# A change to a kernel

A Trainium2 kernel in raw Bass. Each change is traced through the code before it is run; then its result is given, and at the end why.

## The inputs

From the reference program:

~~~python
D_MODEL = 1024
BATCH = 1
SEQ = 256
DEPTH = 1
DEC_BATCH = 8
DEC_SEQ = 8
PAST_LEN = 2048
PAGE_SIZE = 128
D_MIX = D_MODEL
CONV_W = D_MIX // 2
CONV_GROUPS = 8
CONV_K = 3
LRU_W = D_MIX - CONV_W
LRU_HEADS = 8
LRU_HEAD_DIM = LRU_W // LRU_HEADS
LRU_CONV_K = 4
LRU_C = 8.0
N_EXPERTS = 32
TOP_K = 4
D_FF = D_MODEL
SWIGLU_LIMIT = 7.0
SWIGLU_ALPHA = 1.702
MOE_BLOCK = 128
LN_EPS = 1e-5
RMS_EPS = 1e-6
DEEPNORM_ALPHA = (2.0 * DEPTH) ** 0.25
DEEPNORM_BETA = (8.0 * DEPTH) ** -0.25
IN_COLS = 3 * CONV_W + 2 * LRU_W
kernel_name = "hybrid_conv_rglru_moe_decoder_step"
~~~

The reference program's inputs, by name, type and shape:

~~~text
x_prompt: float32 [1, 256, 1024]
x_sample: float32 [8, 8, 1024]
state_conv_a: float32 [1, 8, 2, 512]
state_conv_b: float32 [1, 8, 3, 512]
state_lru_h: float32 [1, 8, 512]
w_in: float32 [1, 1024, 2560]
conv_a_w: float32 [1, 3, 512]
conv_b_w: float32 [1, 4, 512]
conv_b_b: float32 [1, 512]
lru_wa: float32 [1, 8, 64, 64]
lru_ba: float32 [1, 512]
lru_wi: float32 [1, 8, 64, 64]
lru_bi: float32 [1, 512]
lru_lambda: float32 [1, 512]
gn_a: float32 [1, 512]
gn_b: float32 [1, 512]
w_out: float32 [1, 1024, 1024]
ln1_g: float32 [1, 1024]
ln1_b: float32 [1, 1024]
router_w: float32 [1, 1024, 32]
router_b: float32 [1, 32]
exp_w_gate: float32 [1, 32, 1024, 1024]
exp_b_gate: float32 [1, 32, 1024]
exp_w_up: float32 [1, 32, 1024, 1024]
exp_b_up: float32 [1, 32, 1024]
exp_w_down: float32 [1, 32, 1024, 1024]
exp_b_down: float32 [1, 32, 1024]
ln2_g: float32 [1, 1024]
ln2_b: float32 [1, 1024]
~~~

## The kernel

This version passes the check below. Parts that the changes do not touch are left out, as marked.

~~~python
import math
from contextlib import ExitStack
import concourse.bass as bass
from concourse import mybir
P = 128
D = 1024
CH = D // P
SEQ = 256
NB, DS = 8, 8
T = SEQ + NB * DS
TILES = [(0, 128), (128, 128), (256, 64)]
CW = 512
CT = CW // P
# ... lines 14 to 18 left out
NE, TOPK = 32, 4
UT = 64
MAXU = NE + T * TOPK // UT
TABW = MAXU + 2
HALF = D // 2
SLOTW = 4 * D
NSLOT = 6
# ... lines 26 to 35 stand in the diff
CONV_BANKS = [(2, 3), (4, 5), (0, 0)]
LOGIT_BANKS = [1, 7, 3]
# ... lines 38 to 40 left out
NORM_ORDER = (0, 2, 1)
GI = 4 + 128
BIAS_AFTER = 20
LOOP_END = 27
def hybrid_layer(nc, a):
    fp32, bf16 = mybir.dt.float32, mybir.dt.bfloat16
    i32, u32 = mybir.dt.int32, mybir.dt.uint32
    ALU, ACT, AX = mybir.AluOpType, mybir.ActivationFunctionType, mybir.AxisListType
    with ExitStack() as ctx:
# ... lines 50 to 56 left out
        ln_g = late_pad[:, 3 * D:4 * D]
        xT = sb("xT", [P, CH, T])
        ident = sb("ident", [P, P])
        ones = sb("ones", [P, P])
# ... lines 61 to 63 left out
        four_ident = sb("four_ident", [P, NE])
# ... lines 65 to 69 left out
        spread = sb("spread", [P, 3, GI], bf16)
# ... lines 71 to 73 left out
        iota_e = sb("iota_e", [P, NE])
# ... lines 75 to 78 left out
        router_w = sb("router_w", [P, CH, NE])
        router_b = sb("router_b", [P, NE])
        ln_b = sb("ln_b", [P, D])
        stats = sb("stats", [P, 3, 12])
        mean_var = sb("mean_var", [P, 3, 2])
        rstd = sb("rstd", [P, 3])
        shift = sb("shift", [P, 3])
# ... lines 86 to 91 left out
        def carve(parts, *dims):
            n = math.prod(dims)
            v = area[0:parts, at[0]:at[0] + n]
            at[0] += n
            assert at[0] <= AREA, at[0]
            return v if len(dims) == 1 else v.rearrange("p (a b) -> p a b", b=dims[1])
# ... lines 98 to 102 left out
        mult = carve(P, CT, OW)
        gate_c = carve(P, CT, T)
        gl = carve(P, CT, T)
        tmp = carve(P, CT, OW)
        conv_a = mult
# ... lines 108 to 114 stand in the diff
        wi_bd = carve(P, CT, P)
        sq_sum = carve(P, 2, T)
        mixT = sb("mixT", [P, CH, T])
        rms = sb("rms", [P, 6])[:, :]
        states = sb("states", [P, CT, 64])[:, :, :]
# ... lines 120 to 123 left out
        place = sb("place", [P, 3, NE])[:, :, :]
        gate_of = sb("gate_of", [P, 3, NE])[:, :, :]
        gates_T = ln_b[:, HALF + HALF // 2:HALF + HALF // 2 + P + UT]
        down_bias = ln_b[:, 0:HALF]
        y_least = ln_b[:, HALF:HALF + HALF // 2].bitcast(bf16)
# ... lines 129 to 142 stand in the diff
        pos = carve(P, 3, NE)
        first_member = carve(P, 3, UT)
# ... lines 145 to 151 stand in the diff
        rests = [unit_area[:, 0:D], unit_area[:, D:2 * D]]
        xT_flat = xT[:, :, :].rearrange("p c t -> p (c t)")
        mixT_flat = mixT[:, :, :].rearrange("p c t -> p (c t)")
        x_parts = [xT_flat[:, k * HALF:(k + 1) * HALF].bitcast(bf16) for k in range(5)] + \
            [mixT_flat[:, k * HALF:(k + 1) * HALF].bitcast(bf16) for k in range(3)]
        x_rows = mixT_flat[:, 3 * HALF:4 * HALF]
        xTu = mixT_flat[:, 4 * HALF:5 * HALF]
        states_out = mixT_flat[0:OUTS, 0:CW]
        bias_raw = mixT_flat[0:3 * NE, 0:2 * D].rearrange("p (m n) -> p m n", m=2)
        chosen = sb("chosen", [P, 3, NE], bf16)
        bank = [ctx.enter_context(nc.psum_tensor(f"bank{i}", [P, 512], fp32)) for i in range(8)]
        S = {n: sem(n) for n in (
            "params_in gatew_in router_in ln1_in ln2_in "
            "ident_ok four_ok consts_ok pads_ok bd_zero hist_ok "
            "xt_psum xt_dve xt_act chan_psum chan_ok lam_dve lam_act lam_ok "
            "proj_done xl_ok gl_ok c_ok bank_dve plain_ok xc_ok gates_psum sig_ok gelu_in gelu_t ath_ok one_m mult_ok "
            "x_scaled h_ok sqb_ok rmsb_psum rmsb_in rmsb_ok yb_ok conv_ok gained_ok squared sqa_ok rmsa_psum rmsa_in rmsa_ok "
# ... lines 169 to 180 left out
        x_in, x1_ok, ln2_ok = ([sem(f"{n}{t}") for t in range(3)] for n in ("x_in", "x1_ok", "ln2_ok"))
# ... lines 182 to 197 left out
        def slot(s):
            return ring[:, s, :].rearrange("p (c n) -> p c n", n=D)
# ... lines 200 to 206 left out
        def _(sp):
# ... lines 208 to 210 left out
            for i, (g, s) in enumerate(IN_GROUPS[:3]):
                group = ring[:, s, :].rearrange("p (c n) -> p c n", n=CW)
                if i == 0:
                    for c in range(CH):
                        sp.dma_start(group[:, c, :], w_in_v[:, c, g * CW:(g + 1) * CW])\
# ... lines 216 to 222 stand in the diff
                for odd in range(2):
                    sp.dma_start(dst[64 * odd:64 * odd + 64, :, 64 * odd:64 * odd + 64],
# ... lines 225 to 231 left out
            sp.dma_start(router_w[:, :, :], a["router_w"][0].rearrange("(c p) e -> p c e", p=P))\
                .then_inc(S["router_in"], 16)
            sp.dma_start(router_b[:, :], a["router_b"].partition_broadcast(P).rearrange("p o n -> p (o n)"))\
                .then_inc(S["router_in"], 16)
# ... lines 236 to 243 left out
            sp.dma_start(slot(5), w_out_v[:, CT:CH, :]).then_inc(slot_loaded[5], 16)
            sp.wait_ge(S["proj_done"], 4 * CT)
            sp.dma_start(slot(3), w_out_v[:, 0:CT, :]).then_inc(slot_loaded[3], 16)
# ... lines 247 to 249 left out
            sp.wait_ge(S["states_ok"], 1)
            for s in range(3):
# ... lines 252 to 262 stand in the diff
                    .then_inc(S["down_bias_in"], 16)
            def pad_load(s, e, dst):
# ... lines 265 to 268 left out
                sp.sem_inc(S["sp_step"], 1)
                sp.dma_start(dst, slot_src(s, e)).then_inc(pad_loaded[s], 16)
# ... lines 271 to 300 left out
            for t, (t0, n) in enumerate(TILES):
                sp.wait_ge(ln2_ok[t], 1)
                dst = a["y_prompt"][0, t0:t0 + n, :] if t < 2 else a["y_sample"].rearrange("b s d -> (b s) d")
# ... lines 304 to 307 left out
        def _(pool):
            g = nc.gpsimd
            step = [0]
            def settle(ins):
                step[0] += 1
                ins.then_inc(S["pool_step"], 1)
                pool.wait_ge(S["pool_step"], step[0])
# ... lines 315 to 363 left out
            for j in range(CT):
                last = put_samples(j, OUT_SA, 2, cv_pad[:, j, samples], SEG - 2)
# ... lines 366 to 375 stand in the diff
            pool.wait_ge(S["low_zero"], 1)
            def move_pads(e, before, src, slots=NSLOT):
                used = pool.value_load(units_through[0:1, before], min_val=1, max_val=MAXU)
                freed = (half_used[0], S["gate_done"], half_used[1], S["up_done"], half_used[2], S["y_done"])
                for s in range(slots):
                    pool.wait_ge(pad_loaded[s], e * 16)
                    pool.wait_ge(freed[s], used)
                    pool.sem_inc(S["pool_step"], 1)
                    before_it = (s - 1) % NSLOT
                    pool.wait_ge(slot_loaded[before_it], (e - (s == 0)) * 16 + 16 * (PRIOR[before_it] + 1))
                    pool.sem_inc(S["pool_step"], 1)
# ... lines 387 to 397 left out
            for t in range(2):
                pool.wait_ge(S["ln2_scaled"], t + 1)
                g.tensor_tensor(result[:, t, :], result[:, t, :], ln2_b[:, :], ALU.add).then_inc(ln2_ok[t], 1)
        @block.scalar
        def _(act):
            s_ = nc.scalar
            step = [0]
            def settle(ins):
                step[0] += 1
                ins.then_inc(S["act_step"], 1)
                act.wait_ge(S["act_step"], step[0])
            for row, name, n in ((ROW_WA, "conv_a_w", 3), (ROW_WB, "conv_b_w", 4)):
                act.dma_start(params[row:row + n, :], a[name][0]).then_inc(S["params_in"], 16)
            for row, name in ((ROW_CB, "conv_b_b"), (ROW_BA, "lru_ba"), (ROW_BI, "lru_bi"), (ROW_LAM, "lru_lambda"),
                              (ROW_GA, "gn_a"), (ROW_GB, "gn_b")):
                act.dma_start(params[row:row + 1, :], a[name]).then_inc(S["params_in"], 16)
            act.dma_start(params[ROW_SA:ROW_SB, :], a["state_conv_a"][0].rearrange("b k c -> (b k) c"))\
# ... lines 415 to 421 stand in the diff
                    s_.copy(xT[:, 4:8, t * P:(t + 1) * P], bank[2 * t + 1][:, :].rearrange("p (c n) -> p c n", c=4))\
# ... lines 423 to 427 left out
            s_.activation(small[:, 1, :], small[:, 0, :], ACT.Exp, scale=-1.0).then_inc(S["lam_act"], 1)
            act.wait_ge(S["lam_dve"], 2)
            s_.activation(small[:, 3, :], small[:, 2, :], ACT.Ln).then_inc(S["lam_act"], 1)
            for j in range(CT):
                act.wait_ge(S["proj_done"], j + 1)
                s_.copy(xl_pad[:, j, HIST:S0], bank[FIRST_BANKS[j]][:, 0:SEQ])
                s_.copy(xl_pad[:, j, S0:FW].rearrange("p (b s) -> p b s", s=SEG)[:, :, HIST:SEG],
                        bank[FIRST_BANKS[j]][:, SEQ:T].rearrange("p (b s) -> p b s", s=DS)).then_inc(S["xl_ok"], 1)
            for j in range(CT):
                act.wait_ge(S["proj_done"], CT + j + 1)
                s_.copy(gl[:, j, :], bank[j][:, 0:T]).then_inc(S["gl_ok"], 1)
# ... lines 439 to 461 left out
            act.wait_ge(S["sqb_ok"], 1)
# ... lines 463 to 471 left out
            s_.activation(rms[0:UT, 2:3], rms[0:UT, 2:3], ACT.Sqrt).then_inc(S["rmsb_ok"], 1)
            act.wait_ge(S["plain_ok"], CT)
            s_.activation(tmp[:, :, 0:T], plain_a[:, :, 0:T], ACT.Square).then_inc(S["squared"], 1)
            act.wait_ge(S["rmsa_in"], 1)
            s_.activation(rms[:, 3:5], rms[:, 3:5], ACT.Sqrt)
            s_.activation(rms[0:UT, 5:6], rms[0:UT, 5:6], ACT.Sqrt).then_inc(S["rmsa_ok"], 1)
            def send_states():
                    act.wait_ge(S["states_psum"], 1)
                    s_.copy(states_out, bank[6][0:OUTS, :]).then_inc(S["states_sb"], 1)
                    act.wait_ge(S["states_sb"], 1)
                    for name, col, n in (("prompt_conv_a", OUT_PA, 2), ("prompt_conv_b", OUT_PB, 3),
                                         ("prompt_lru_h", OUT_PH, 1),
                                         ("sample_conv_a", OUT_SA, 16), ("sample_conv_b", OUT_SB, 24),
                                         ("sample_lru_h", OUT_SH, 8)):
                        dst = a[name][0]
# ... lines 487 to 532 stand in the diff
            act.wait_ge(S["xu_psum"], 1)
            s_.copy(xTu, bank[3][:, :]).then_inc(S["xu_ok"], 1)
            for t in range(2):
                act.wait_ge(S["rest_ok"], t + 1)
                s_.copy(x_parts[3 * t + 1], rests[t]).then_inc(S["mid_ok"], 1)
            act.wait_ge(S["rest_ok"], 3)
            s_.copy(x_parts[7][0:UT, :], rests[0][0:UT]).then_inc(S["mid_ok"], 1)
            s_.copy(x_parts[6][UT:P, :], rests[0][0:UT]).then_inc(S["mid_ok"], 1)
            act.wait_ge(S["banks_open"], 1)
            for t, (t0, n) in enumerate(TILES):
                for h_ in range(2):
                    s_.mul(sum_bank(t, h_), x[0:n, t, h_ * HALF:(h_ + 1) * HALF], ALPHA).then_inc(S["seeded"], 1)
# ... lines 545 to 554 left out
            def unit(u, more_to_come):
                act.wait_ge(S["gate_free"], u + 1)
                s_.activation(sig, bank[0][:, :], ACT.Sigmoid, scale=SWISH).then_inc(S["sig_done"], 1)
# ... lines 558 to 571 stand in the diff
                act.wait_ge(S["y_rest_ok"], u + 1)
                s_.copy(y_parts[1], bank[1][:, :]).then_inc(S["y_mid_ok"], 1)
# ... lines 574 to 576 left out
            for t, (t0, n) in enumerate(TILES):
                act.wait_ge(S["ln2_var"], t + 1)
                s_.activation(rstd[0:n, t:t + 1], rstd[0:n, t:t + 1], ACT.Sqrt).then_inc(S["ln2_rstd"], 1)
                if t < 2:
                    act.wait_ge(S["ln2_rstd"], t + 1)
                    act.wait_ge(S["ln2_centred"], t + 1)
                    s_.mul(result[:, t, :], result[:, t, :], rstd[:, t:t + 1]).then_inc(S["ln2_scaled"], 1)
        @block.vector
        def _(dve):
            v = nc.vector
            step = [0]
            def settle(ins):
                step[0] += 1
                ins.then_inc(S["dve_step"], 1)
                dve.wait_ge(S["dve_step"], step[0])
# ... lines 592 to 598 left out
            v.reduce_sum(four_ident[:, :], ident[:, :].rearrange("p (j e) -> p e j", e=NE), AX.X)\
                .then_inc(S["four_ok"], 1)
            for t in range(3):
                dve.wait_ge(S["xt_psum"], t + 1)
                if t < 2:
                    v.tensor_copy(xT[:, 0:4, t * P:(t + 1) * P], bank[2 * t][:, :].rearrange("p (c n) -> p c n", c=4))\
                        .then_inc(S["xt_dve"], 1)
                else:
# ... lines 607 to 613 stand in the diff
            ab, q, w, lnw, d, rec, res, extra = (small[:, i, :] for i in range(8))
            v.scalar_tensor_tensor(ab, lam, -1.0, lam, ALU.mult, ALU.max).then_inc(S["lam_dve"], 1)
            dve.wait_ge(S["lam_act"], 1)
            v.tensor_scalar(w, q, 1.0, None, ALU.add).then_inc(S["lam_dve"], 1)
# ... lines 618 to 650 left out
            v.tensor_copy(bias_sel[:, :], four_ident[0:3 * NE, 0:1].to_broadcast([3 * NE, UT])).then_inc(S["sel_ok"], 1)
            arg = tmp[:, :, 0:T]
            dve.wait_ge(S["gl_ok"], CT)
# ... lines 654 to 659 stand in the diff
                dve.wait_ge(S["proj_done"], 3 * CT + j + 1)
# ... lines 661 to 668 left out
            v.scalar_tensor_tensor(mult, tmp, 1.0, mult, ALU.add, ALU.mult).then_inc(S["one_m"], 1)
# ... lines 670 to 680 left out
            v.tensor_tensor_scan(h, decay.rearrange("p c w -> p (c w)"), drive.rearrange("p c w -> p (c w)"),
                                 0.0, ALU.mult, ALU.add).then_inc(S["h_ok"], 1)
# ... lines 683 to 719 left out
            def inv_rms_in(col, s):
# ... lines 721 to 724 left out
                v.reciprocal(rms[0:UT, col + 2:col + 3], rms[0:UT, col + 2:col + 3]).then_inc(S[s], 1)
            gated_a(0)
            gated_a(1)
            dve.wait_ge(S["rmsb_psum"], 1)
# ... lines 729 to 734 stand in the diff
                n = TILES[t][1]
                for h_ in range(2):
# ... lines 737 to 743 left out
            for t in range(3):
                dve.wait_ge(S["lru_psum"], t + 1)
# ... lines 746 to 749 left out
            dve.wait_ge(S["rmsa_ok"], 1)
# ... lines 751 to 769 stand in the diff
                dve.wait_ge(S["out_psum"], i + 1)
                dve.wait_ge(S["lru_left"], 3)
# ... lines 772 to 806 stand in the diff
                                           ALU.add, ALU.is_equal)
# ... lines 808 to 814 stand in the diff
                                   unit_steps[:, :].unsqueeze(1).to_broadcast([P, NE, T // UT - 1]), ALU.is_gt))
            settle(v.reduce_sum(n_more, more, AX.X))
            settle(v.tensor_tensor_scan(ends[:, 1:NE + 1], n_more, ones[:, 0:NE], 0.0, ALU.add, ALU.add))
            v.tensor_copy(units_through[:, :], ends[0:1, 1:NE + 1])
            v.tensor_scalar(last_unit[:, :], ends[0:1, NE:NE + 1], -1.0, None, ALU.add)
            v.tensor_scalar(ended, ends[:, 1:NE + 1], part_1[:, 0:1], None, ALU.is_lt)
# ... lines 821 to 841 stand in the diff
            settle(v.tensor_copy(gate_parts[:, :, :, 1], gate_rest))
            settle(v.tensor_tensor(gate_parts[:, :, :, 2], gate_rest, gate_parts[:, :, :, 1], ALU.subtract))
# ... lines 844 to 848 left out
            for t in range(2):
                dve.wait_ge(S["hi_ok"], t + 1)
                v.tensor_tensor(rests[t], x[:, t, :], x_parts[3 * t], ALU.subtract).then_inc(S["rest_ok"], 1)
            dve.wait_ge(S["rest_ok"], 2)
            dve.wait_ge(S["mid_ok"], 1)
            v.tensor_tensor(x_parts[2], rests[0], x_parts[1], ALU.subtract).then_inc(S["parts_ok"], 1)
# ... lines 855 to 860 left out
            v.tensor_tensor(x_parts[5], rests[1], x_parts[4], ALU.subtract).then_inc(S["parts_ok"], 1)
# ... lines 862 to 880 left out
                v.scalar_tensor_tensor(hid, bank[1][:, :], 1.0, hid, ALU.add, ALU.mult).then_inc(S["hid_ok"], 1)
# ... lines 882 to 899 left out
            for t, (t0, n) in enumerate(TILES):
# ... lines 901 to 903 left out
                for h_ in range(2):
                    cols = slice(h_ * HALF, (h_ + 1) * HALF)
# ... lines 906 to 910 left out
            v.scalar_tensor_tensor(result[0:n, t, :], result[0:n, t, :], rstd[0:n, t:t + 1], ln2_b[0:n, :],
                                   ALU.mult, ALU.add).then_inc(ln2_ok[t], 1)
        @block.tensor
        def _(pe):
            mm = nc.tensor.matmul
# ... lines 916 to 922 left out
                last.then_inc(S["xt_psum"], 1)
# ... lines 924 to 932 stand in the diff
                pe.wait_ge(S["xc_ok"], j + 1)
# ... lines 934 to 948 left out
            for c in range(CH):
                pe.wait_ge(arrived[c] if c < CH - 1 else slot_loaded[first_slot], 16)
# ... lines 951 to 958 left out
            for gi, (g, s) in enumerate(IN_GROUPS):
# ... lines 960 to 963 left out
                for j in range(CT):
# ... lines 965 to 975 left out
                    if gi == 2:
                        if j == 0:
                            pe.wait_ge(S["gatew_in"], 64)
# ... lines 979 to 984 stand in the diff
                sides = [(h_, c) for h_ in range(2) for c in range(CT)] if t < 2 else \
                    [(h_, c) for c in range(CT) for h_ in range(2)]
                for h_, c in sides:
                    out = bank[banks[h_]][0:n, :] if t < 2 else bank[banks[h_]][UT * h_:UT * h_ + UT, :]
                    last = mm(out, mixT[:, grp * CT + c, t0:t0 + n], slot(s)[:, c, h_ * 512:(h_ + 1) * 512],
                              start=c == 0, stop=c == CT - 1, skip_group_check=t == 2)
                return last
# ... lines 992 to 994 left out
            for t in range(3):
# ... lines 996 to 998 left out
                if t == 1:
# ... lines 1000 to 1056 stand in the diff
            for t, (t0, n) in enumerate(TILES):
                for t2 in range(t):
# ... lines 1059 to 1081 left out
            def transposed(b, src, s):
                for c in range(4):
                    last = nc.tensor.transpose(bank[b][:, c * P:(c + 1) * P],
                                               src.rearrange("p (k c) -> p c k", c=4)[:, c, :], ident[:, :])
                last.then_inc(S[s], 1)
            def open_bank(b):
                return mm(bank[b][:, :], ones_bf[0:3 * NE, :], bias_parts[:, 0, 0:HALF], start=True, stop=True)
# ... lines 1089 to 1094 stand in the diff
            mm(bank[0][0:1, 0:TABW], expert_col[0:TABW, :], ident[0:TABW, 0:TABW], start=True, stop=True)\
                .then_inc(S["expert_psum"], 1)
            open_bank(6).then_inc(S["banks_open"], 1)
            pe.wait_ge(S["rows_ok"], 1)
# ... lines 1099 to 1131 left out
            def gated_biases():
                pe.wait_ge(S["down_bias_in"], 64)
                for g, t, h_ in ((0, 0, 0), (1, 0, 1), (2, 1, 0), (3, 1, 1), (0, 2, 0), (1, 2, 1)):
                    rows = slice(g * NE, (g + 1) * NE)
                    cols = slice(0, P) if t < 2 else slice(P, P + UT)
                    mm(sum_bank(t, h_), gates_T[rows, cols], down_bias[rows, :],
                       start=False, stop=False, skip_group_check=True)
            def combine(u, final=False):
                pe.wait_ge(S["spread_ok"], u + 1)
# ... lines 1141 to 1149 left out
            def unit(u, e, results=None, more_to_come=True):
# ... lines 1151 to 1156 left out
                if more_to_come:
                    pe.wait_ge(S["gates_T_ok"], 1)
                    pe.wait_ge(S["parts_ok"], 3)
# ... lines 1160 to 1176 stand in the diff
                with pe.Fori(first, end) as before:
                    e = pe.value_load(unit_expert[0:1, bass.ds(before + 1, 1)], min_val=0, max_val=NE - 1)
                    pe.wait_ge(S["spread_ok"], before + 1)
# ... lines 1180 to 1186 left out
            pe.wait_ge(S["spread_ok"], n_last)
# ... lines 1188 to 1211 left out
~~~

## The check

Each version is built for the chip and then run in the instruction-level simulator with its race detector on. The run must end, and the outputs must be finite and agree with the reference within bounds. A version can fail by a data race, a semaphore race, a deadlock, NaN or inf, wrong values, a read of memory that it has not written, or a refusal by the build. The simulator fills memory that was never written with NaN and refuses most reads of bytes that still belong to an earlier tile. The race detector takes semaphore waits and drains, with what follows from them, as order. Queue order serves between TensorE's matmuls and transposes, except in the row-tile case below; on another engine it does not order a compute instruction's write after an earlier compute instruction's read, whatever the distance. It also counts as data races, when nothing orders them, two engines on one PSUM bank and 32-partition quadrant, reads included; two matmuls from different row tiles of one tiling mode into one bank and quadrant; and two Pool instructions in which different Q7 cores both read or both write the same 16 partitions, the cores being counted from each operand's start partition. A wait on an engine's compute instruction covers its earlier compute instructions. Most reads of SBUF or PSUM bytes last written under another tensor's name are refused, padding included.

## Change 1, to the kernel above

~~~diff
--- before.py
+++ after.py
@@ -26,10 +26,13 @@
 ALPHA = 2.0 ** 0.25
 LIMIT, SWISH = 7.0, 1.702
 LN_EPS, RMS_EPS = 1e-5, 1e-6
+BELOW, TAKEN = -3e38, 3e38
+X1_SHARES = (1, 2, 1)
 LRU_C = 8.0
 GELU_A, GELU_B = 0.044715, math.sqrt(2.0 / math.pi)
 ROW_WA, ROW_WB, ROW_CB, ROW_BA, ROW_BI, ROW_LAM, ROW_GA, ROW_GB = 0, 3, 7, 8, 9, 10, 11, 12
-ROW_SA, ROW_SB, ROW_H0, ROWS = 13, 29, 53, 61
+ROW_SA, ROW_SB, ROW_H0, ROW_LG, ROW_LB, ROWS = 13, 29, 53, 61, 63, 65
+CHAN = 68
 OUT_PA, OUT_PB, OUT_PH, OUT_SA, OUT_SB, OUT_SH, OUTS = 0, 2, 5, 6, 22, 46, 54
 IN_GROUPS = [(3, 3), (4, 4), (2, 5), (0, 3), (1, 4)]
 LRU_BANKS = [(4, 5), (6, 1), (0, 0)]
@@ -108,7 +111,7 @@
         conv_gained = drive
         plain_a = decay
         params = carve(ROWS, CW)
-        chan = carve(P, CT, 64)
+        chan = carve(P, CT, CHAN)
         lam8 = carve(P, 2, CT)
         small = carve(P, 8, CT)
         wa_bd = carve(P, CT, P)
@@ -129,14 +132,16 @@
         area, AREA = unit_area, 4 * HALF
         at[0] = 0
         logit_part = carve(P, 3, P)
-        logits = carve(P, 3, NE)
+        logits = carve(P, 3, NE + 8 - TOPK)
+        replaced = carve(P, 3, NE + 8 - TOPK)
         top_v = carve(P, 3, 8)
-        top_i = carve(P, 3, 8)
-        top_f = carve(P, 3, TOPK)
-        gates = carve(P, 3, TOPK)
+        exps = carve(P, 3, NE)
         gsum = carve(P, 6)
-        onehot = carve(P, 3, TOPK * NE)
-        chosen_f = carve(P, 3, NE)
+        gained_w = carve(P, CH, NE)
+        shifted_w = logit_part[:, 0:2, :].rearrange("p t (a e) -> p (t a) e", e=NE)
+        const_part = carve(P, 2 * NE)
+        logit_const = carve(P, 2 * NE)
+        logit_base = carve(P, 3, NE)
         more = carve(P, NE, T // UT - 1)
         n_more = carve(P, NE)
         ends = carve(P, NE + 1)
@@ -145,7 +150,6 @@
         ended = carve(P, NE)
         expert_col = carve(P, 1)
         first_place = carve(P, 3)
-        picked = carve(P, 3, TOPK * NE)
         gate_rest = carve(P, 3, NE)
         hTu, hid, sig, y_most = (unit_area[:, i * HALF:(i + 1) * HALF] for i in range(4))
         y_parts = [y_most.bitcast(bf16)[:, 0:HALF], y_most.bitcast(bf16)[:, HALF:], y_least]
@@ -216,7 +220,7 @@
                             .then_inc(arrived[c] if c < CH - 1 else slot_loaded[s], 16)
                     continue
                 if i == 1:
-                    sp.wait_ge(S["params_in"], 16 * 11)
+                    sp.wait_ge(S["params_in"], 16 * 13)
                 sp.dma_start(group, w_in_v[:, :, g * CW:(g + 1) * CW]).then_inc(slot_loaded[s], 16)
             sp.wait_ge(S["bd_zero"], 1)
             for dst, name in ((wa_bd, "lru_wa"), (wi_bd, "lru_wi")):
@@ -252,11 +256,11 @@
                 sp.dma_start(pad_of(1, s), slot_src(s, 1)).then_inc(pad_loaded[s], 16)
             sp.wait_ge(S["rmsa_psum"], 1)
             sp.dma_start(pad_of(1, 3), slot_src(3, 1)).then_inc(pad_loaded[3], 16)
-            for s, done in ((5, "lru_psum"), (3, "out_psum")):
-                sp.wait_ge(S[done], 3)
+            for s, done, n in ((5, "lru_psum", 3), (3, "out_psum", 4)):
+                sp.wait_ge(S[done], n)
                 sp.dma_start(ring[:, s, :], slot_src(s, 0)).then_inc(slot_loaded[s], 16)
             for t in range(3):
-                sp.wait_ge(x1_ok[t], 1)
+                sp.wait_ge(x1_ok[t], X1_SHARES[t])
             for g in range(4):
                 h_ = g % 2
                 sp.dma_start(down_bias[g * NE:(g + 1) * NE, :], a["exp_b_down"][0][:, h_ * HALF:(h_ + 1) * HALF])\
@@ -366,10 +370,14 @@
             last.then_inc(S["states_ok"], 1)
             pool.wait_ge(S["ln1_in"], 32)
             pool.wait_ge(S["norm_ok"], 1)
-            settle(g.tensor_tensor(x[:, 0, :], x[:, 0, :], ln_g[:, :], ALU.mult))
-            g.tensor_tensor(x[:, 0, :], x[:, 0, :], ln_b[:, :], ALU.add).then_inc(x1_ok[0], 1)
-            pool.wait_ge(S["out_psum"], 3)
-            pool.wait_ge(x1_ok[0], 1)
+            settle(g.tensor_tensor(x[0:UT, 2, :], x[0:UT, 2, :], ln_g[0:UT, :], ALU.mult))
+            g.tensor_tensor(x[0:UT, 2, :], x[0:UT, 2, :], ln_b[0:UT, :], ALU.add).then_inc(x1_ok[2], 1)
+            pool.wait_ge(x1_ok[2], 1)
+            pool.wait_ge(S["norm_ok"], 2)
+            settle(g.tensor_tensor(x[:, 1, HALF:], x[:, 1, HALF:], ln_g[:, HALF:], ALU.mult))
+            settle(g.tensor_tensor(x[:, 1, HALF:], x[:, 1, HALF:], ln_b[:, HALF:], ALU.add))
+            pool.sem_inc(x1_ok[1], 1)
+            pool.wait_ge(S["out_psum"], 4)
             g.memset(x_parts[7][UT:P, :], 0.0).then_inc(S["low_zero"], 1)
             pool.wait_ge(S["tab_ok"], 1)
             pool.wait_ge(S["parts_ok"], 3)
@@ -415,7 +423,10 @@
                 .then_inc(S["params_in"], 16)
             act.dma_start(params[ROW_SB:ROW_H0, :], a["state_conv_b"][0].rearrange("b k c -> (b k) c"))\
                 .then_inc(S["params_in"], 16)
-            act.dma_start(params[ROW_H0:ROWS, :], a["state_lru_h"][0]).then_inc(S["params_in"], 16)
+            act.dma_start(params[ROW_H0:ROW_LG, :], a["state_lru_h"][0]).then_inc(S["params_in"], 16)
+            for row, name in ((ROW_LG, "ln1_g"), (ROW_LB, "ln1_b")):
+                act.dma_start(params[row:row + 2, :], a[name].rearrange("o (h n) -> (o h) n", h=2))\
+                    .then_inc(S["params_in"], 16)
             for t in range(3):
                 act.wait_ge(S["xt_psum"], t + 1)
                 if t < 2:
@@ -487,46 +498,46 @@
                         if "conv" in name:
                             dst = dst.rearrange("b k c -> (b k) c")
                         act.dma_start(dst, states_out[col:col + n, :]).then_inc(S["states_dma"], 16)
-            def x1t(t):
-                act.wait_ge(S["x1t_psum"], NORM_ORDER.index(t) + 1)
-                if t < 2:
-                    for h_ in range(2):
-                        last = s_.copy(xT[:, 4 * h_:4 * h_ + 4, t * P:(t + 1) * P],
-                                       bank[((2, 3), (4, 5))[t][h_]][:, :].rearrange("p (c n) -> p c n", c=4))
-                else:
-                    last = s_.copy(xT[:, :, 2 * P:T], bank[0][:, :].rearrange("p (c n) -> p c n", c=CH))
-                last.then_inc(S["x1t_act"], 1)
+            def x1t(t, h_, count):
+                act.wait_ge(S["x1t_psum"], count)
+                s_.copy(xT[:, 4 * h_:4 * h_ + 4, t * P:(t + 1) * P],
+                        bank[((2, 3), (4, 5))[t][h_]][:, :].rearrange("p (c n) -> p c n", c=4))\
+                    .then_inc(S["x1t_act"], 1)
             def logit_parts(t):
                 n = TILES[t][1]
                 act.wait_ge(S["part_psum"], NORM_ORDER.index(t) + 1)
-                if t < 2:
-                    s_.copy(logit_part[:, t, :], bank[LOGIT_BANKS[t]][:, 0:n]).then_inc(S["part_ok"], 1)
-                else:
-                    s_.copy(logit_part[:, t, :].rearrange("p (a n) -> p a n", n=UT),
-                            bank[LOGIT_BANKS[t]][:, 0:UT].unsqueeze(1).to_broadcast([P, 2, UT]))\
-                        .then_inc(S["part_ok"], 1)
-            for i, t in enumerate(NORM_ORDER):
+                s_.copy(logit_part[:, t, 0:n], bank[LOGIT_BANKS[t]][:, 0:n]).then_inc(S["part_ok"], 1)
+            def root(t):
                 n = TILES[t][1]
-                act.wait_ge(S["var_ok"], i + 1)
+                act.wait_ge(S["var_ok"], NORM_ORDER.index(t) + 1)
                 s_.activation(rstd[0:n, t:t + 1], rstd[0:n, t:t + 1], ACT.Sqrt).then_inc(S["rstd_ok"], 1)
-                if t == 0:
-                    act.wait_ge(S["shift_ok"], 1)
-                    s_.activation(x[:, 0, :], x[:, 0, :], ACT.Identity, bias=shift[:, 0:1],
-                                  scale=rstd[:, 0:1]).then_inc(S["norm_ok"], 1)
-                if i == 1:
-                    x1t(NORM_ORDER[0])
-            logit_parts(NORM_ORDER[0])
-            for t in NORM_ORDER[1:]:
-                x1t(t)
-                logit_parts(t)
+            def normed(t):
+                n = TILES[t][1]
+                act.wait_ge(S["shift_ok"], NORM_ORDER.index(t) + 1)
+                s_.activation(x[0:n, t, :], x[0:n, t, :], ACT.Identity, bias=shift[0:n, t:t + 1],
+                              scale=rstd[0:n, t:t + 1]).then_inc(S["norm_ok"], 1)
+            root(0)
+            root(2)
+            x1t(0, 0, 1)
+            x1t(0, 1, 1)
+            act.wait_ge(S["x1t_psum"], 2)
+            s_.copy(xT[:, :, 2 * P:T], bank[0][:, :].rearrange("p (c n) -> p c n", c=CH)).then_inc(S["x1t_act"], 1)
+            normed(2)
+            x1t(1, 0, 3)
+            logit_parts(0)
+            x1t(1, 1, 4)
+            root(1)
+            logit_parts(2)
+            logit_parts(1)
+            normed(1)
             send_states()
             for i, t in enumerate(NORM_ORDER):
                 act.wait_ge(S["top_ok"], i + 1)
-                s_.activation(gates[:, t, :], top_v[:, t, 0:TOPK], ACT.Exp, bias=gsum[:, t:t + 1],
-                              accum_out=gsum[:, 3 + t:4 + t]).then_inc(S["exp_ok"], 1)
-            act.wait_ge(S["out_psum"], 3)
+                s_.activation(exps[:, t, :], logits[:, t, 0:NE], ACT.Exp, bias=gsum[:, t:t + 1])\
+                    .then_inc(S["exp_ok"], 1)
+            act.wait_ge(S["out_psum"], 4)
             for t, (t0, n) in enumerate(TILES):
-                act.wait_ge(x1_ok[t], 1)
+                act.wait_ge(x1_ok[t], X1_SHARES[t])
                 s_.copy(x_parts[3 * t][0:n, :], x[0:n, t, :]).then_inc(S["hi_ok"], 1)
             act.wait_ge(S["gathered"], 1)
             s_.copy(x_rows, bank[3][:, :]).then_inc(S["rows_ok"], 1)
@@ -558,14 +569,14 @@
                 if more_to_come:
                     act.wait_ge(S["gathered"], u + 2)
                     s_.copy(x_rows, bank[3][:, :]).then_inc(S["rows_ok"], 1)
-                act.wait_ge(S["spread_psum"], u + 1)
-                s_.copy(spread.rearrange("p t n -> p (t n)")[:, 0:2 * GI + 4 + UT], bank[0][:, 0:2 * GI + 4 + UT])\
-                    .then_inc(S["spread_ok"], 1)
                 act.wait_ge(S["hu_psum"], u + 1)
                 s_.copy(hTu, bank[1][:, :]).then_inc(S["hu_ok"], 1)
                 if more_to_come:
                     act.wait_ge(S["xu_psum"], u + 2)
                     s_.copy(xTu, bank[3][:, :]).then_inc(S["xu_ok"], 1)
+                act.wait_ge(S["spread_psum"], u + 1)
+                s_.copy(spread.rearrange("p t n -> p (t n)")[:, 0:2 * GI + 4 + UT], bank[0][:, 0:2 * GI + 4 + UT])\
+                    .then_inc(S["spread_ok"], 1)
                 act.wait_ge(S["y_done"], u + 1)
                 act.wait_ge(S["gate_slot_ok"], u + 1)
                 s_.mul(y_parts[0], bank[1][:, :], gate_slot[:, 0:1]).then_inc(S["y_hi_ok"], 1)
@@ -607,7 +618,7 @@
                     v.tensor_copy(xT[:, 0:4, 2 * P:T], bank[4][:, 0:256].rearrange("p (c n) -> p c n", c=4))\
                         .then_inc(S["xt_dve"], 1)
             dve.wait_ge(S["chan_psum"], 1)
-            v.tensor_copy(chan[:, :, 0:ROWS], bank[3][:, 0:CT * 64].rearrange("p (c n) -> p c n", c=CT)[:, :, 0:ROWS])\
+            v.tensor_copy(chan[:, :, 0:ROWS], bank[3][:, 0:CT * CHAN].rearrange("p (c n) -> p c n", c=CT)[:, :, 0:ROWS])\
                 .then_inc(S["chan_ok"], 1)
             dve.wait_ge(S["chan_ok"], 1)
             lam = chan[:, :, ROW_LAM]
@@ -654,6 +665,16 @@
             settle(v.tensor_tensor(arg, gl, gl, ALU.mult))
             settle(v.tensor_scalar(arg, arg, GELU_A, 1.0, ALU.mult, ALU.add))
             v.tensor_tensor(arg, arg, gl, ALU.mult).then_inc(S["gelu_in"], 1)
+            dve.wait_ge(S["router_in"], 32)
+            for dst, row in ((gained_w, ROW_LG), (shifted_w, ROW_LB)):
+                for h_ in range(2):
+                    part = slice(4 * h_, 4 * h_ + 4)
+                    last = v.tensor_tensor(dst[:, part, :], router_w[:, part, :],
+                                           chan[:, :, row + h_].unsqueeze(2).to_broadcast([P, 4, NE]), ALU.mult)
+            settle(last)
+            v.reduce_sum(const_part[:, 0:NE], gained_w.rearrange("p c e -> p e c"), AX.X)
+            v.reduce_sum(const_part[:, NE:], shifted_w.rearrange("p c e -> p e c"), AX.X)
+            v.memset(logits[:, :, NE:], BELOW)
             dve.wait_ge(S["gelu_t"], 1)
             settle(v.scalar_tensor_tensor(gl, arg, 1.0, gl, ALU.add, ALU.mult))
             def masked_v(j):
@@ -729,6 +750,8 @@
             inv_rms_in(0, "rmsb_in")
             gated_a(2)
             gated_a(3)
+            v.tensor_copy(logit_const[:, 0:NE], bank[7][:, UT:UT + NE])
+            v.tensor_tensor(logit_const[:, NE:], bank[7][:, UT + NE:UT + 2 * NE], router_b[:, :], ALU.add)
             dve.wait_ge(S["squared"], 1)
             v.reduce_sum(sq_sum[:, 1, :], sq.rearrange("p c t -> p t c"), AX.X).then_inc(S["sqa_ok"], 1)
             def add_product(t, banks, col, s):
@@ -751,19 +774,24 @@
             def moments(halves, t, n, s):
                 v.bn_stats(stats[0:n, t, 0:6], halves[0])
                 settle(v.bn_stats(stats[0:n, t, 6:12], halves[1]))
+                inverse_variance(t, n, s)
+            def inverse_variance(t, n, s):
                 settle(v.bn_aggr(mean_var[0:n, t, :], stats[0:n, t, :].rearrange("p (a b) -> p a b", b=6)))
                 settle(v.tensor_scalar(rstd[0:n, t:t + 1], mean_var[0:n, t, 1:2], LN_EPS, None, ALU.add))
                 v.reciprocal(rstd[0:n, t:t + 1], rstd[0:n, t:t + 1]).then_inc(S[s], 1)
-            def offset(t):
-                v.scalar_tensor_tensor(shift[:, t:t + 1], mean_var[:, t, 0:1], -1.0, rstd[:, t:t + 1],
+            def base_logits(t):
+                n, i = TILES[t][1], NORM_ORDER.index(t)
+                dve.wait_ge(S["rstd_ok"], i + 1)
+                v.scalar_tensor_tensor(shift[0:n, t:t + 1], mean_var[0:n, t, 0:1], -1.0, rstd[0:n, t:t + 1],
                                        ALU.mult, ALU.mult).then_inc(S["shift_ok"], 1)
-            def affine(dst, t, n, centred, count, root, s, order):
-                v.scalar_tensor_tensor(dst[0:n, t, :], dst[0:n, t, :], mean_var[0:n, t, 0:1], ln_g[0:n, :],
-                                       ALU.subtract, ALU.mult).then_inc(S[centred], 1)
-                dve.wait_ge(S[centred], count)
-                dve.wait_ge(S[root], order.index(t) + 1)
-                v.scalar_tensor_tensor(dst[0:n, t, :], dst[0:n, t, :], rstd[0:n, t:t + 1], ln_b[0:n, :],
-                                       ALU.mult, ALU.add).then_inc(s, 1)
+                dve.wait_ge(S["shift_ok"], i + 1)
+                settle(v.scalar_tensor_tensor(logit_base[0:n, t, :], logit_const[0:n, 0:NE], shift[0:n, t:t + 1],
+                                              logit_const[0:n, NE:], ALU.mult, ALU.add))
+            def affine(dst, t):
+                settle(v.scalar_tensor_tensor(dst[:, t, :], dst[:, t, :], mean_var[:, t, 0:1], ln_g[:, :],
+                                              ALU.subtract, ALU.mult))
+                v.scalar_tensor_tensor(dst[:, t, :], dst[:, t, :], rstd[:, t:t + 1], ln_b[:, :],
+                                       ALU.mult, ALU.add).then_inc(x1_ok[t], 1)
             dve.wait_ge(S["ln1_in"], 32)
             def residual(t):
                 n, i = TILES[t][1], NORM_ORDER.index(t)
@@ -772,35 +800,43 @@
                 add_product(t, [bank[i] for i in CONV_BANKS[t]], 3, "resid_ok")
                 dve.wait_ge(S["resid_ok"], i + 1)
                 moments([x[0:n, t, h_ * HALF:(h_ + 1) * HALF] for h_ in range(2)], t, n, "var_ok")
+            def half_residual(t, h_, done):
+                cols = slice(h_ * HALF, (h_ + 1) * HALF)
+                dve.wait_ge(S["out_psum"], done)
+                v.scalar_tensor_tensor(x[:, t, cols], bank[CONV_BANKS[t][h_]][:, :], rms[:, 3 + t:4 + t], x[:, t, cols],
+                                       ALU.mult, ALU.add).then_inc(S["resid_ok"], 1)
+                dve.wait_ge(S["resid_ok"], done)
+                settle(v.bn_stats(stats[:, t, 6 * h_:6 * h_ + 6], x[:, t, cols]))
             def best_experts(t):
-                n = P
-                dve.wait_ge(S["logit_psum"], NORM_ORDER.index(t) + 1)
-                settle(v.tensor_tensor(logits[0:n, t, :], bank[LOGIT_BANKS[t]][0:n, 0:NE], router_b[0:n, :], ALU.add))
-                settle(v.max(top_v[0:n, t, :], logits[0:n, t, :]))
-                v.tensor_scalar(gsum[0:n, t:t + 1], top_v[0:n, t, 0:1], -1.0, None, ALU.mult).then_inc(S["top_ok"], 1)
-                settle(v.max_index(top_i[0:n, t, :].bitcast(u32), top_v[0:n, t, :], logits[0:n, t, :]))
-                settle(v.tensor_copy(top_f[0:n, t, :], top_i[0:n, t, 0:TOPK].bitcast(u32)))
-                hot = onehot[0:n, t, :].rearrange("p (k e) -> p k e", e=NE)
-                settle(v.tensor_tensor(hot, iota_e[0:n, :].unsqueeze(1).to_broadcast([n, TOPK, NE]),
-                                       top_f[0:n, t, :].unsqueeze(2).to_broadcast([n, TOPK, NE]), ALU.is_equal))
-                settle(v.reduce_sum(chosen_f[0:n, t, :], hot.rearrange("p k e -> p e k"), AX.X))
-                v.tensor_copy(chosen[0:n, t, :], chosen_f[0:n, t, :]).then_inc(S["chosen_ok"], 1)
-            def normed_gates(t):
-                n = P
-                dve.wait_ge(S["exp_ok"], NORM_ORDER.index(t) + 1)
-                settle(v.reciprocal(gsum[0:n, 3 + t:4 + t], gsum[0:n, 3 + t:4 + t]))
-                settle(v.tensor_scalar(gates[0:n, t, :], gates[0:n, t, :], gsum[0:n, 3 + t:4 + t], None, ALU.mult))
+                n, i = TILES[t][1], NORM_ORDER.index(t)
+                dve.wait_ge(S["logit_psum"], i + 1)
+                settle(v.scalar_tensor_tensor(logits[0:n, t, 0:NE], bank[LOGIT_BANKS[t]][0:n, 0:NE], rstd[0:n, t:t + 1],
+                                              logit_base[0:n, t, :], ALU.mult, ALU.add))
+                if n < P:
+                    settle(v.tensor_copy(logits[n:P, t, 0:NE], logits[0:n, t, 0:NE]))
+                settle(v.max(top_v[:, t, :], logits[:, t, 0:NE]))
+                settle(v.memset(top_v[:, t, TOPK:], BELOW))
+                settle(v.match_replace(replaced[:, t, :], top_v[:, t, :], logits[:, t, :], TAKEN))
+                v.tensor_tensor(chosen[:, t, :], replaced[:, t, 0:NE], logits[:, t, 0:NE], ALU.not_equal)\
+                    .then_inc(S["chosen_ok"], 1)
+                v.tensor_scalar(gsum[:, t:t + 1], top_v[:, t, 0:1], -1.0, None, ALU.mult).then_inc(S["top_ok"], 1)
             residual(0)
-            dve.wait_ge(S["states_ok"], 1)
             settle(v.memset(ends[:, 0:1], 0.0))
-            dve.wait_ge(S["rstd_ok"], 1)
-            offset(0)
-            for i, t in enumerate(NORM_ORDER[1:]):
-                residual(t)
-                affine(x, t, TILES[t][1], "centred_ok", i + 1, "rstd_ok", x1_ok[t], NORM_ORDER)
-            dve.wait_ge(S["router_in"], 32)
-            for t in NORM_ORDER:
-                best_experts(t)
+            residual(2)
+            half_residual(1, 0, 3)
+            base_logits(0)
+            base_logits(2)
+            dve.wait_ge(S["x1t_psum"], 1)
+            affine(x, 0)
+            half_residual(1, 1, 4)
+            inverse_variance(1, P, "var_ok")
+            best_experts(0)
+            base_logits(1)
+            best_experts(2)
+            best_experts(1)
+            dve.wait_ge(S["norm_ok"], 2)
+            settle(v.tensor_tensor(x[:, 1, 0:HALF], x[:, 1, 0:HALF], ln_g[:, 0:HALF], ALU.mult))
+            v.tensor_tensor(x[:, 1, 0:HALF], x[:, 1, 0:HALF], ln_b[:, 0:HALF], ALU.add).then_inc(x1_ok[1], 1)
             def members(dst, where, u):
                 for t in range(3):
                     last = v.tensor_scalar(dst[:, t, :], iota_s[:, :], unit_base[:, u], where(t),
@@ -808,7 +844,7 @@
                 last.then_inc(S["member_ok"], 1)
             dve.wait_ge(S["rank_psum"], 1)
             rank = bank[6][:, 0:3 * NE].rearrange("p (t e) -> p t e", e=NE)
-            settle(v.scalar_tensor_tensor(first_place[:, :], rank[:, :, 0], 1.0, chosen_f[:, :, 0], ALU.add, ALU.mult))
+            settle(v.scalar_tensor_tensor(first_place[:, :], rank[:, :, 0], 1.0, chosen[:, :, 0], ALU.add, ALU.mult))
             members(first_member, lambda t: first_place[:, t:t + 1], slice(0, 1))
             counts = bank[6][:, 3 * NE:4 * NE]
             settle(v.tensor_tensor(more, counts.unsqueeze(2).to_broadcast([P, NE, T // UT - 1]),
@@ -821,21 +857,20 @@
             settle(v.scalar_tensor_tensor(pos, ends[:, 0:NE].unsqueeze(1).to_broadcast([P, 3, NE]), float(UT),
                                           rank, ALU.mult, ALU.add))
             v.reduce_sum(expert_col, ended, AX.X).then_inc(S["expert_col_ok"], 1)
-            settle(v.scalar_tensor_tensor(place, pos, 1.0, chosen_f, ALU.add, ALU.mult))
+            settle(v.scalar_tensor_tensor(place, pos, 1.0, chosen[:, :, :], ALU.add, ALU.mult))
             def gated_members(src, e):
                 v.tensor_copy(scatter[:, :, :].rearrange("p t (h s) -> p t h s", h=2),
                               src[:, :, :].unsqueeze(2).to_broadcast([P, 3, 2, UT]))
                 v.tensor_copy(gate_and_ident[:, :, 0:4].unsqueeze(2), gate_parts[:, :, e, :])\
                     .then_inc(S["gated_ok"], 1)
-            for t in range(3):
-                normed_gates(t)
             dve.wait_ge(S["expert_psum"], 1)
             v.tensor_scalar(unit_expert[:, :], bank[0][0:1, 0:TABW], float(NE - 1), None, ALU.min)\
                 .then_inc(S["tab_ok"], 1)
-            picks = picked.rearrange("p t (k e) -> p t k e", e=NE)
-            settle(v.tensor_tensor(picks, onehot.rearrange("p t (k e) -> p t k e", e=NE),
-                                   gates.unsqueeze(3).to_broadcast([P, 3, TOPK, NE]), ALU.mult))
-            settle(v.reduce_sum(gate_of, picks.rearrange("p t k e -> p t e k"), AX.X))
+            dve.wait_ge(S["exp_ok"], 3)
+            settle(v.tensor_tensor(gate_of, exps, chosen[:, :, :], ALU.mult))
+            settle(v.reduce_sum(gsum[:, 3:6], gate_of, AX.X))
+            settle(v.reciprocal(gsum[:, 3:6], gsum[:, 3:6]))
+            settle(v.tensor_tensor(gate_of, gate_of, gsum[:, 3:6].unsqueeze(2).to_broadcast([P, 3, NE]), ALU.mult))
             dve.wait_ge(S["gate_ident_ok"], 2)
             settle(v.tensor_copy(gate_parts[:, :, :, 0], gate_of))
             settle(v.tensor_tensor(gate_rest, gate_of, gate_parts[:, :, :, 0], ALU.subtract))
@@ -924,9 +959,9 @@
             pe.wait_ge(S["xt_dve"], 3)
             pe.wait_ge(S["xt_act"], 3)
             def by_channel():
-                pe.wait_ge(S["params_in"], 16 * 11)
+                pe.wait_ge(S["params_in"], 16 * 13)
                 for j in range(CT):
-                    last = nc.tensor.transpose(bank[3][:, j * 64:j * 64 + ROWS], params[:, j * P:(j + 1) * P],
+                    last = nc.tensor.transpose(bank[3][:, j * CHAN:j * CHAN + ROWS], params[:, j * P:(j + 1) * P],
                                                ident[0:ROWS, 0:ROWS])
                 last.then_inc(S["chan_psum"], 1)
             def gate_products(j):
@@ -979,6 +1014,8 @@
                         gate_products(j)
                     if gi == 4 and j == 1:
                         pe.wait_ge(S["consts_ok"], 6)
+                        pe.wait_ge(S["sqb_ok"], 1)
+                        mm(bank[7][:, UT:UT + 2 * NE], ones[:, :], const_part, start=True, stop=True)
                         sum_squares(0, "sqb_ok", "rmsb_psum")
             def out_product(t, banks, grp, s):
                 t0, n = TILES[t]
@@ -1000,57 +1037,62 @@
                     sum_squares(3, "sqa_ok", "rmsa_psum")
                 out_product(t, LRU_BANKS[t], 1, 5).then_inc(S["lru_psum"], 1)
             pe.wait_ge(slot_loaded[3], 48)
-            for i, t in enumerate(NORM_ORDER):
-                if i:
-                    pe.wait_ge(S["lru_left"], 3)
-                out_product(t, CONV_BANKS[t], 0, 3).then_inc(S["out_psum"], 1)
+            out_product(0, CONV_BANKS[0], 0, 3).then_inc(S["out_psum"], 1)
+            pe.wait_ge(S["lru_left"], 3)
+            out_product(2, CONV_BANKS[2], 0, 3).then_inc(S["out_psum"], 1)
+            def half_product(t, h_):
+                t0, n = TILES[t]
+                for c in range(CT):
+                    last = mm(bank[CONV_BANKS[t][h_]][:, :], mixT[:, c, t0:t0 + n],
+                              slot(3)[:, c, h_ * 512:(h_ + 1) * 512], start=c == 0, stop=c == CT - 1)
+                last.then_inc(S["out_psum"], 1)
             def states_rows():
                 pe.wait_ge(S["states_ok"], 1)
                 for j in range(CT):
-                    last = nc.tensor.transpose(bank[6][0:OUTS, j * P:(j + 1) * P], states[:, j, 0:OUTS],
+                    last = nc.tensor.transpose(bank[2][0:OUTS, j * P:(j + 1) * P], states[:, j, 0:OUTS],
                                                ident[:, :])
                 last.then_inc(S["states_psum"], 1)
-            pe.wait_ge(S["router_in"], 32)
-            pe.wait_ge(S["four_ok"], 1)
-            def x1t(t):
-                t0, n = TILES[t]
-                pe.wait_ge(x1_ok[t], 1)
-                for c in range(CH):
+            def x1t(t, chunks, done):
+                n = TILES[t][1]
+                pe.wait_ge(S["resid_ok"], done)
+                for c in chunks:
                     b, col = ((2, 4)[t] + c // 4, (c % 4) * P) if t < 2 else (0, c * n)
                     last = nc.tensor.transpose(bank[b][:, col:col + n], x[0:n, t, c * P:(c + 1) * P],
                                                ident[0:n, 0:n])
                 last.then_inc(S["x1t_psum"], 1)
-            def router(t):
+            def router(t, chunks, copied):
                 t0, n = TILES[t]
-                pe.wait_ge(S["x1t_act"], NORM_ORDER.index(t) + 1)
-                for c in range(CH):
+                pe.wait_ge(S["x1t_act"], copied)
+                for c in chunks:
                     j = c % 4
-                    last = mm(bank[LOGIT_BANKS[t]][j * NE:(j + 1) * NE, 0:n], router_w[:, c, :], xT[:, c, t0:t0 + n],
+                    last = mm(bank[LOGIT_BANKS[t]][j * NE:(j + 1) * NE, 0:n], gained_w[:, c, :], xT[:, c, t0:t0 + n],
                               start=c < 4, stop=c >= 4, tile_position=(0, j * NE), skip_group_check=True)
-                last.then_inc(S["part_psum"], 1)
+                return last
             def logit_sum(t):
+                n = TILES[t][1]
                 pe.wait_ge(S["part_ok"], NORM_ORDER.index(t) + 1)
-                mm(bank[LOGIT_BANKS[t]][:, 0:NE], logit_part[:, t, :], four_ident[:, :], start=True, stop=True)\
+                mm(bank[LOGIT_BANKS[t]][0:n, 0:NE], logit_part[:, t, 0:n], four_ident[:, :], start=True, stop=True)\
                     .then_inc(S["logit_psum"], 1)
-            def stay_warm(n, b=2):
+            def stay_warm(n, b=6):
                 for _ in range(n):
                     mm(bank[b][:, 0:CH * NE], ident[:, :], router_w[:, :, :].rearrange("p c e -> p (c e)"),
                        start=True, stop=True)
-            first, second, third = NORM_ORDER
-            x1t(first)
-            stay_warm(2, 6)
-            router(first)
-            x1t(second)
-            stay_warm(2, 6)
-            logit_sum(first)
-            router(second)
-            logit_sum(second)
+            whole, lower, upper = range(CH), range(4), range(4, CH)
+            half_product(1, 0)
+            x1t(0, whole, 1)
+            x1t(2, whole, 2)
+            half_product(1, 1)
+            pe.wait_ge(S["four_ok"], 1)
+            x1t(1, lower, 3)
+            router(0, whole, 2).then_inc(S["part_psum"], 1)
+            x1t(1, upper, 4)
+            logit_sum(0)
+            router(2, whole, 3).then_inc(S["part_psum"], 1)
+            router(1, lower, 4)
+            router(1, upper, 5).then_inc(S["part_psum"], 1)
+            logit_sum(2)
+            logit_sum(1)
             states_rows()
-            stay_warm(1)
-            x1t(third)
-            stay_warm(2)
-            router(third)
-            logit_sum(third)
             stay_warm(4)
             pe.wait_ge(S["states_sb"], 1)
             pe.wait_ge(S["chosen_ok"], 3)
@@ -1089,6 +1131,8 @@
             pe.wait_ge(S["bias_split"], 1)
             for b in (5, 7, 4, 2):
                 open_bank(b)
+            for t in range(3):
+                pe.wait_ge(x1_ok[t], X1_SHARES[t])
             pe.wait_ge(S["member_ok"], 1)
             first_gather()
             pe.wait_ge(S["expert_col_ok"], 1)
@@ -1160,17 +1204,17 @@
                     pe.wait_ge(S["low_zero"], 1)
                     pe.wait_ge(S["member_ok"], u + 2)
                     gather()
+                pe.wait_ge(S["hid_ok"], u + 1)
+                transposed(1, hid, "hu_psum")
+                if more_to_come:
+                    pe.wait_ge(S["rows_ok"], u + 2)
+                    transposed(3, x_rows, "xu_psum")
                 pe.wait_ge(S["glu_ok"], u + 1)
                 pe.wait_ge(S["gated_ok"], u + 1)
                 for t, (t0, n) in enumerate(TILES):
                     last = mm(bank[0][:, t * GI:t * GI + 4 + n], scatter[0:n, t, :], gate_and_ident[0:n, t, 0:4 + n],
                               start=True, stop=True)
                 last.then_inc(S["spread_psum"], 1)
-                pe.wait_ge(S["hid_ok"], u + 1)
-                transposed(1, hid, "hu_psum")
-                if more_to_come:
-                    pe.wait_ge(S["rows_ok"], u + 2)
-                    transposed(3, x_rows, "xu_psum")
                 pe.wait_ge(S["hu_ok"], u + 1)
                 product(1, 2, hTu, "y_done", e, pieces=not more_to_come)
             def later_units(first, end):
~~~

### Trace

1. The hunks in order.
- Constants: BELOW, TAKEN, X1_SHARES; ROWS 61→65, CHAN=68.
- `chan` grows by 4·4 floats per partition.
- `unit_area` is recarved: logits 36 wide, `replaced`, `exps`, `gained_w`, `const_part`, `logit_const`, `logit_base`; top-index and onehot buffers go.
- SP: params_in 16·13, out_psum 4, x1_ok by shares.
- Pool: affine of tile 2 and half of tile 1.
- ACT: two parameter DMAs; new x1t, root, normed and exp order; spread copy later in `unit`.
- DVE: chan copy, weight folding, logit_const from bank 7, base_logits, half residuals, match_replace routing, gates.
- PE: chan transposes, const matmul to bank 7, half products, transposes of the raw residual, `states_rows` from bank 6 to bank 2, `stay_warm` default from bank 2 to bank 6, x1_ok waits, `unit` order.

2. Parameters. The DMAs on params_in were 2+6+1+1+1 = 11; two more give 13, and both printed waits say 16·13. Rows 61..62 hold ln1_g and 63..64 ln1_b, each as two rows of 512. The transpose at `j * CHAN` ends at 3·68+65 = 269, inside bank 3, and the DVE reads 4·68 = 272 columns viewed and cut to 65. `chan[:, :, row + h_]` holds channel 512h+128j+p, matching router chunk 4h+j. The definition of the first AREA is left out; growth there is 64 bytes.

3. unit_area space: 384+108+108+24+96+6+256+64+64+96 = 1206, then 128+32+33+96+192+32+1+3+96 = 1819 of 2048 columns. `shifted_w` lies over two tiles of `logit_part`, 256 columns, and its reduce precedes every ACT write of logit_part through resid_ok → x1t_psum → x1t_act → part_psum. The allocation of unit_area itself is left out.

4. Algebra. LN(x)·W = rstd·Σx·g·W + shift·Σg·W + Σb·W, shift = −mean·rstd. `const_part` is summed over partitions by `ones`, then router_b is added to the second half. Each of the two reads of bank 7 has one PSUM input. Their end is covered by sqa_ok, on which the later sum_squares(3) is keyed. The increment of sqb_ok and the bank of sum_squares are left out, so this place stays resting on unseen lines.

5. PE and DVE counts. out_psum: tile 0 →1, tile 2 →2, half (1,0) →3, half (1,1) →4. DVE waits 1, 2, 3, 4, and resid_ok follows. x1t waits resid_ok 1, 2, 3, 4 and writes banks 2/3, 0, 4, 5, each after the DVE read of that bank. ACT's x1t_act is 2 after tile 0, 3 after tile 2, 4 and 5 after tile 1's halves. Routers wait 2, 3, 4, 5. These agree.

6. Is there a cycle? ACT `normed(2)` needs shift_ok 2, from base_logits(2), which needs only rstd_ok 2. DVE half_residual(1,1) needs out_psum 4, issued by PE after x1t(2), which needs resid_ok 2. `root(1)` needs var_ok 3, given before best_experts(0). `normed(1)` needs shift_ok 3, after logit_psum 1, which needs part_ok 1 only. No cycle in the printed waits.

7. Writes of x. affine(x,0) follows x1t_psum 1, so PE has read tile 0. normed(2) follows x1t_psum 2, normed(1) follows x1t_psum 4. Pool takes columns HALF: of tile 1 after norm_ok 2, DVE takes 0:HALF after the same; x1_ok[1] reaches 2 only with both increments. The shares wait cannot be met by one of them.

8. Routing. `max` gives eight values; the last four become BELOW, matching the four pad columns, so match_replace changes four real logits, and not_equal marks them. All steps that depend on each other are settled. Tile 2's rows 64..127 are filled by a copy from rows 0..63. 3e38 is finite in fp32. gate_of = exps·chosen divided by its sum is the softmax over the chosen four.

9. The states rows. PE now does
`last = nc.tensor.transpose(bank[2][0:OUTS, j * P:(j + 1) * P], states[:, j, 0:OUTS],` and increments states_psum. Who reads bank 2? ACT's `send_states` is printed in the kernel: `act.wait_ge(S["states_psum"], 1)` then `s_.copy(states_out, bank[6][0:OUTS, :])`. Does any hunk alter that line? The ACT hunk starts at old line 487, with `if "conv" in name:` as context, below that copy; the hunk before it ends near line 421. The copy still reads bank 6, partitions 0..53, all 512 columns.

10. What does PE do in bank 6 at that time? After `states_rows()` comes `stay_warm(4)`, whose default is now `b=6`: four matmuls into `bank[b][:, 0:CH * NE]`, bank 6, columns 0..255, all partitions. The next PE wait is `pe.wait_ge(S["states_sb"], 1)`, after them. ACT is released by states_psum, raised by the last transpose, which precedes the warm matmuls. Nothing orders the ACT read against these four PE writes. Their bytes overlap and so do bank and quadrants 0 and 1. The Trainium skill's PSUM page says a TensorE write and a ScalarE read on one bank and quadrant at once raise a collision, at any columns, and that the hardware does not arbitrate.

11. Could another wait close it? ACT reaches send_states after `normed(1)`, which needs shift_ok 3 from the DVE. base_logits(1) on the DVE needs logit_psum 1 and rstd_ok 3, neither from the warm matmuls. ACT's last PE facts before the copy are part_psum 3 and states_psum 1, both earlier in PE's queue than stay_warm(4). The PE wait on states_sb comes too late. The pair is therefore unordered on every schedule.

12. Values as well: bank 6 holds the old LRU product of tile 1 (LRU_BANKS[1] = (6, 1)) or warm-up products, not the states. It has been written, so the copy need not meet unwritten bytes; the state outputs would be finite and wrong. That is a second result of the same mismatch, seen only when outputs are compared.

13. Remaining places. `unit`: hid transposes to bank 1 now precede the spread matmuls to bank 0; ACT takes hu, xu, then spread in the same order, and PE waits glu_ok before writing bank 0. ACT's hu copy itself waits for hu_psum, and no cycle shows there. PE's x1_ok waits come after chosen_ok 3; Pool and DVE supply the shares without PE's later work. `rests` overwrites logits and gained_w only after exp_ok 3 and logit_psum 3.

14. Weighing. The certain fault is the unordered PE write and ACT read of bank 6, met by the race detector while the kernel runs; wrong state outputs come behind it. The forecast is a data race in PSUM bank 6 between `stay_warm(4)` and the copy in `send_states`.

Verdict before the run: it fails with a data race (chance of passing: 3 in 100).

### Result

The version failed with a data race.

~~~text
PsumBankConflict: PSUM bank conflict (core 0): Activation READ(bank6) and the earlier PE WRITE(bank6) both use PSUM bank 6, partitions 0-31, and nothing orders them: the earlier instruction is PE instruction #310 and engine Activation is only synchronized with PE instructions through #306.
Prior Instruction I-2392 :  PE Matmult out=[dt.float32@bank6_set:[[512, 128], [1, 256]]] in=[dt.float32@router_w_set:[[256, 128], [1, 256]], dt.float32@ident_set:[[128, 128], [1, 128]]] start_tensor_calc=True stop_tensor_calc=True tile_size=(128, 128) tile_position=(0, 0) 
Current Instruction I-1380 : ACT TensorCopy wait:S[states_psum]>=1 out=[dt.float32@mixT_set:[[2560, 54], [1, 512]]] in=[dt.float32@bank6_set:[[512, 54], [1, 512]]]  update:S[states_sb]++1
~~~

## Trying a fix

Steps 9 and 10 found this: PE instruction #310 is a `stay_warm(4)` product in bank 6, while Activation, ordered only through #306, reads that bank in `send_states`. The copy must follow `states_rows` to bank 2; moving PE back would undo the change.

~~~diff
--- before.py
+++ after.py
@@ -489,5 +489,5 @@
             def send_states():
                     act.wait_ge(S["states_psum"], 1)
-                    s_.copy(states_out, bank[6][0:OUTS, :]).then_inc(S["states_sb"], 1)
+                    s_.copy(states_out, bank[2][0:OUTS, :]).then_inc(S["states_sb"], 1)
                     act.wait_ge(S["states_sb"], 1)
                     for name, col, n in (("prompt_conv_a", OUT_PA, 2), ("prompt_conv_b", OUT_PB, 3),
~~~

The copy now reads the rows that `states_psum` announces. The warm products stay in bank 6, and PE waits for `states_sb` before `open_bank(2)`. The transposes into bank 2 follow `x1t_act` 2, so ACT's earlier read of that bank is over. No count or space changes. The remaining risk is a later fault that the early stop hid, in the routing, the gates or the reordered `unit`, some of which rests on left-out lines. Chance of passing: 88 in 100.

The patched version passed the check.

The run confirms that the build, the orders and the compared outputs hold with the copy on bank 2; the patched version was not run on a chip. The patch cures the fault and gives up nothing of the change. In the try's cause, "moving PE back would undo the change" is too wide: it would undo only this move, since the routing and half products stay.

## Why change 1 failed

The deciding rule, stated in the check and in the Trainium skill's PSUM page, is that a TensorE write and a ScalarE read of one bank and quadrant must be ordered. Before the change, the default warm-up went to bank 2, and the `stay_warm(2, 6)` calls stood before `states_rows()`. A chip would be harmed: by the code the copy never takes the states, and an overlap can raise `PSUM_COLLISION` (not run).

The trace in hindsight. The forecast was right; steps 9, 10 and 11 decide the case and hold.

Step 6 is too narrow where it says that `logit_psum` 1 "needs part_ok 1 only": PE reaches `logit_sum(0)` after `x1t(1, upper, 4)`, which waits for `resid_ok` 4. The DVE gives that in `half_residual(1, 1, 4)`, before `best_experts(0)`, so no cycle follows. It is too narrow too where it says that `base_logits(2)` "needs only rstd_ok 2": on the DVE it stands after `half_residual(1, 0, 3)`, which waits for `out_psum` 3. PE raises that count before `x1t(0, whole, 1)`, so no cycle follows there either.

Step 12's second fault, finite wrong state outputs, follows from the code but was not seen in a run; the patched version reads bank 2. The unseen `sqb_ok` increment and `sum_squares` bank of step 4 are settled for the simulator by the pass, as is the absence of a cycle in steps 6 and 13. Steps 2 and 3 rested partly on left-out allocations; the build succeeded.

To carry over. When a change moves a PSUM result to another bank and gives the old bank to filler matmuls, check that every reader of the result on the other engines moved too, and that each read of the filler's new bank by another engine, in the quadrants that the filler writes, is ordered before or after the filler.
